# A change to a kernel

A Trainium2 kernel in Tile. Each change is traced through the code before it is run; then its result is given, and at the end why.

## The inputs

From the reference program:

~~~python
D_MODEL = 1024
BATCH = 1
SEQ = 512
DEPTH = 2
HEAD_DIM = 64
EPS = 1e-6
NEG_INF = -1e30
A_HEADS = 8
A_BRANCHES = ((128, 1), (512, 4), (2048, 16))
T5_BUCKETS = 32
T5_MAX_DIST = 1024
B_HEADS = 8
B_Q_RANK = 768
B_KV_RANK = 256
B_NOPE = 64
B_ROPE = 32
B_V = 64
ROPE_BASE = 10000.0
ATTN_BLOCK = 128
C_GROUPS = 8
C_GROUP_W = 64
C_CHUNK = 128
C_WIDTH = C_GROUPS * C_GROUP_W
D_HEADS = 8
GRID_W = 64
NA_ROWS = 8
NA_COLS = 16
FFN_HIDDEN = -(-8 * D_MODEL // (3 * 256)) * 256
A_WIDTH = A_HEADS * HEAD_DIM
D_WIDTH = D_HEADS * HEAD_DIM
EVEN_IN = 3 * A_WIDTH + B_Q_RANK + B_KV_RANK + B_ROPE
EVEN_MIX = A_WIDTH + B_HEADS * B_V
ODD_IN = 2 * C_WIDTH + 3 * D_WIDTH
ODD_MIX = C_WIDTH + D_WIDTH
N_EVEN = (DEPTH + 1) // 2
N_ODD = DEPTH // 2
DEPTH_2 = 1
HEAD_SIZE = 64
D_RWKV = D_MODEL
N_HEADS_RWKV = D_RWKV // HEAD_SIZE
DECAY_RANK = 64
AAA_RANK = 64
GATE_RANK = 128
VRES_RANK = 32
D_CONV = D_MODEL
CONV_WIDTH = 31
D_FF = 4 * D_MODEL
RMS_EPS = 1e-6
LN_EPS = 1e-5
DEPTH_3 = 1
def setup_inputs(seed=0):
    out = dict(first_inputs(seed))
    for name, value in second_inputs(seed + 1).items():
        if name != "x":
            out[name + "_2"] = value
    for name, value in third_inputs(seed + 2).items():
        if name != "x":
            out[name + "_3"] = value
    return out
def setup_inputs(seed=0):
    import zlib
    import numpy as np
    out = dict(_drawn_inputs(seed))
    spreads = {}
    factors = {'w_decay_up_2': 5.265,
     'k_k_2': 2.712,
     'gn_gain_2': 4.637,
     'gn_bias_2': 8.0,
     'conv_b_2': 8.0,
     'conv_ln_gain_2': 4.426,
     'conv_ln_bias_2': 8.0,
     'rel_bias_3': 6.65,
     'norm_mix_g_3': 3.576,
     'm_conv_w_3': 3.237,
     'm_conv_b_3': 200.0,
     'm_norm_g_3': 27.861,
     'da_lambda_3': 8.0,
     'da_norm_g_3': 25.915,
     'norm_ffn_g_3': 4.461,
     'ffn_conv_b_3': 4.79,
     'norm_ple_g_3': 200.0,
     'w_ple_gate_3': 28.744,
     'norm_final_g_3': 24.369,
     'p_3': 8.0,
     'w_ple_3': 8.0}
    for name, (base, spread) in spreads.items():
        noise = np.random.default_rng([zlib.crc32(name.encode()), seed]).standard_normal(out[name].shape)
        drawn = base * np.exp(spread * noise) if base else spread * noise
        out[name] = __import__('jax').numpy.asarray(drawn.astype(out[name].dtype))
    for name, factor in factors.items():
        out[name] = (out[name] * factor).astype(out[name].dtype)
    return out
~~~

## The kernel

This version passes the check below. Parts that the changes do not touch are left out, as marked.

~~~python
import math
from contextlib import ExitStack
import numpy as np
import concourse.bass as bass
import concourse.tile as tile
from concourse import mybir
F32 = mybir.dt.float32
F32R = mybir.dt.float32r
I32 = mybir.dt.int32
AF = mybir.ActivationFunctionType
ALU = mybir.AluOpType
AX = mybir.AxisListType
PSUM = bass.MemoryType.PSUM
T = 512
# ... lines 15 to 19 left out
class Prog:
    def __init__(self, tc, ctx, a, dbg=None):
# ... lines 22 to 30 left out
        self.lo_on = "v"
# ... lines 32 to 51 left out
    def tmp(self, name, parts=128):
        return self.sp.tile([parts, T], F32, tag="tmp", name=name, bufs=3)
# ... lines 54 to 56 left out
        if self.dbg is not None and name in self.dbg:
            ap_or_fn(self.dbg[name])
    def params(self, group, items):
# ... lines 60 to 63 left out
        stages = [self.tmp(f"parst_{group}{i}")[:, 0:128] for i in range(nt)]
# ... lines 65 to 84 left out
    def wsplit(self, n, width, loads, perm=None):
# ... lines 86 to 88 left out
        with self.tc.high_priority():
            raw = self.wp.tile([128, n, width], F32, tag="raw", name="raw")
            for dst, src in loads:
                nc.sync.dma_start(out=dst(raw), in_=src)
            for k in range(0, n, m):
                r = raw[:, k:min(n, k + m), :]
                hi = self.wp.tile([128, min(m, n - k), width], F32R, tag="whi", name="whi", bufs=4)
                lo = self.wp.tile([128, min(m, n - k), width], F32R, tag="wlo", name="wlo", bufs=4)
                parts.append((hi, lo))
                eng = nc.gpsimd if self.lo_on[self.n_slab % len(self.lo_on)] == "p" else nc.vector
# ... lines 99 to 103 left out
    def mm3(self, ps, whi, wlo, xhi, xlo, start, stop):
        nc = self.nc
        first = self.mm(ps, lhsT=whi, rhs=xhi, start=start, stop=False)
        self.mm(ps, lhsT=whi, rhs=xlo, start=False, stop=False)
        self.mm(ps, lhsT=wlo, rhs=xhi, start=False, stop=stop)
        return first
    def mm(self, *a, **k):
        i = self.nc.tensor.matmul(*a, **k)
        if self.rec is not None:
            self.rec.append(i)
        return i
    def tp(self, *a, **k):
        i = self.nc.tensor.transpose(*a, **k)
        if self.rec is not None:
            self.rec.append(i)
        return i
    def seg(self, *name):
        self.rec = None if name == (None,) else self.segs.setdefault(name, [])
    def issue_after(self, ins, earlier):
        self.tc.add_manual_dep(ins.ins, earlier.ins.name,
                               mybir.DependencyInfo(mybir.DependencyClass.NoSync, mybir.DependencyReason.DATA),
                               reason="issue order")
    def queue_after_sum(self, ins, k):
        if self.norm_ins is not None and k == self.norm_k:
            self.issue_after(ins, self.norm_ins)
            self.norm_ins = None
    def slab(self, W, k0, n, ranges, perm=None):
        width = sum(w for _, w in ranges)
        loads, off = [], 0
        for c0, w in ranges:
            loads.append((lambda t, off=off, w=w: t[:, :, off:off + w],
# ... lines 135 to 175 left out
    def split(self, t, c, pool=None, tag="h", gain=None):
        nc = self.nc
        hi, lo = self.hbuf(c, pool, tag)
        if gain is None:
            nc.scalar.copy(hi, t)
            nc.vector.tensor_tensor(out=lo, in0=t, in1=fr(hi), op=ALU.subtract)
        else:
            nc.scalar.activation(out=hi, in_=t, func=AF.Copy, scale=gain)
            self.split_ins = nc.vector.scalar_tensor_tensor(out=lo, in0=t, scalar=gain, in1=fr(hi), op0=ALU.mult, op1=ALU.subtract)
        return hi, lo
    def sqadd(self, ss, t, c, scale=1.0):
        nc = self.nc
        if c == 0:
            nc.scalar.activation(out=ss, in_=t, func=AF.Square, scale=scale)
        else:
            sq = self.sq("sq")
            nc.scalar.activation(out=sq, in_=t, func=AF.Square, scale=scale)
            (nc.gpsimd if c < 4 else nc.vector).tensor_tensor(out=ss, in0=ss, in1=sq, op=ALU.add)
    def sumsq(self, tiles, scale=None, before=None, ends=1):
# ... lines 195 to 200 left out
        for c, t in enumerate(tiles):
            sc = scale(c) if scale else 1.0
            if c < n - ends:
                self.sqadd(ss, t, c, scale=sc)
            else:
                self.nc.scalar.activation(out=last, in_=t, func=AF.Square, scale=sc)
        return [ss, last][:1 + ends]
    def colsum(self, sss, after=None):
# ... lines 209 to 211 left out
        for i, ss in enumerate(sss):
            for b in range(NB):
                first = i == 0 and b == 0
                self.sum_ins = self.mm(ps[:, 0:8] if first else ps[:, b * 2:b * 2 + 2],
                                                lhsT=ss[:, b * 128:(b + 1) * 128],
                                                rhs=self.one_z if first else self.ones[:, 0:2],
                                                start=first, stop=i == len(sss) - 1 and b == NB - 1)
                if after is not None:
                    self.issue_after(self.sum_ins, after)
# ... lines 221 to 260 left out
    def norm_in(self, gain):
        act = {}
        def before(c):
            act[c] = self.split(self.x[c], c, gain=self.col(gain[0], gain[1] + c))
# ... lines 265 to 286 left out
def fm_groups(c0, n, per=4, last=()):
    out, m = [], 0
    sizes = [per] * ((n - sum(last)) // per) + list(last)
    for k in sizes:
        out.append(([(c0 + m * 128, k * 128)], [(m + i, i * 128, 128) for i in range(k)]))
        m += k
    return out
class Block1:
    def attn_pools(self, st):
        tc = self.tc
        self.ap = st.enter_context(tc.tile_pool(name="attn", bufs=1))
        self.app = st.enter_context(tc.tile_pool(name="attnp", bufs=2))
    def attend(self, scores, bias, vt, po):
        nc = self.nc
        for q0 in (0, 2):
            PTs = []
            for e in range(2):
                PT = self.app.tile([128, NB, T // 2], F32, tag="PT", name="PT", bufs=4)
                PTs.append(PT)
                for qb in (q0, q0 + 1):
# ... lines 307 to 311 left out
                    if bias is not None:
                        nc.vector.tensor_tensor_reduce(out=p, in0=ps, in1=bias(e, qb), scale=1.0, scalar=3.0e38,
                                                       op0=ALU.add, op1=ALU.min, accum_out=mn)
                        nc.scalar.activation(out=p, in_=p, func=AF.Exp, scale=-1.0, bias=mn, accum_out=den)
                    else:
                        nc.vector.tensor_reduce(out=mn, in_=ps, axis=AX.X, op=ALU.min)
                        nc.scalar.activation(out=p, in_=ps, func=AF.Exp, scale=-1.0, bias=mn, accum_out=den)
# ... lines 319 to 321 left out
                    else:
                        nc.scalar.activation(out=p, in_=p, func=AF.Copy, scale=den)
# ... lines 324 to 335 left out
    def evac_v(self, v, y):
        nc = self.nc
        def f(b, ps, c0=0):
            nc.scalar.activation(out=v[:, b, c0:c0 + ps.shape[-1]], in_=ps, func=AF.Copy, scale=y[:, b:b + 1])
        return f
    def toeplitz_table(self, tab, onehot, add, nh, name):
# ... lines 342 to 346 left out
        for c in range(0, n, T):
            w = min(T, n - c)
            oh, ad, o = self.tmp("oh")[0:32, 0:w], self.tmp("ad")[0:nh, 0:w], self.tmp("o")[0:nh, 0:w]
# ... lines 350 to 368 left out
    def layer0(self):
        nc, a, tc = self.nc, self.a, self.tc
        with ExitStack() as st:
# ... lines 372 to 374 left out
            W = a["ev_w_in"][0]
# ... lines 376 to 381 left out
            kt = [ap.tile([128, T], F32, name=f"k{h}") for h in range(4)]
# ... lines 383 to 390 left out
            def ev_k(m, ps):
                nc.vector.tensor_tensor(out=kt[m], in0=ps, in1=R, op=ALU.mult)
# ... lines 393 to 399 left out
            def ev_c(m, ps):
                if m == 8:
                    t = self.tmp("kpe")
# ... lines 403 to 405 left out
                t = self.tmp("cq")
                nc.vector.tensor_tensor(out=t, in0=ps, in1=R, op=ALU.mult)
                if m < 6:
                    cq[m] = self.split(t, m, ap, "c", self.col("ev_q_gain", m))
                    self.sqadd(ssq, t, m)
                else:
                    cq[m] = self.split(t, m, ap, "c", self.col("ev_kv_gain", m - 6))
                    self.sqadd(sskv, t, m - 6)
            gr = fm_groups(1536, 8)
            gr.append(([(2560, 32)], [(8, 0, 32)]))
# ... lines 416 to 423 left out
            for m in range(4):
                Th = [self.toeplitz(tabA, 2 * m + e, 127, 896, "toep") for e in range(2)]
                def sc(e, qb, ps):
                    self.mm(ps, lhsT=qz[2 * m + e][:, qb * 128:(qb + 1) * 128], rhs=kt[m], start=True, stop=True)
# ... lines 428 to 430 left out
                mix[m] = self.split(po, m)
            self.dump("a_out", lambda d: [nc.sync.dma_start(out=d[i], in_=fr(mix[i][0])) for i in range(4)])
            qh, kh = {}, {}
            def ev_uq(tid, ps):
# ... lines 435 to 441 left out
                sh = self.tmp("rsh")
                nc.scalar.copy(sh, ps)
                t = self.tmp("rt")
                nc.vector.tensor_tensor(out=t, in0=ps, in1=CR, op=ALU.mult)
                sw = self.tmp("rsw")
# ... lines 447 to 484 left out
            for m in range(4):
# ... lines 486 to 489 left out
                mix[4 + m] = self.split(po, 4 + m)
            self.dump("b_out", lambda d: [nc.sync.dma_start(out=d[i], in_=fr(mix[4 + i][0])) for i in range(4)])
            self.gemm_fm(a["ev_w_out"][0], 4, [mix[4 + i] for i in range(4)], fm_groups(0, 8, last=LAST), self.resid)
    def rope(self, t, C, S):
        nc = self.nc
        sw = self.tmp("kswap")[64:96, :]
# ... lines 496 to 501 left out
    def ffn_swiglu(self, layer, extra=None):
# ... lines 503 to 505 left out
        with self.tc.tile_pool(name="ffn", bufs=1) as fp:
            if extra is not None:
                extra = extra(fp)
            for c0, n in ((0, 12), (12, 10)):
                hid = {}
                part = {}
                def ev(tid, ps):
# ... lines 513 to 515 left out
                    if kind == "g":
                        nc.scalar.activation(out=t, in_=t, func=AF.Silu)
                        part[c] = t
                        if extra is not None and c % 4 == 0:
                            next(extra)
                    else:
                        nc.gpsimd.tensor_tensor(out=t, in0=t, in1=part[c], op=ALU.mult)
                        hid[c] = self.split(t, c, fp, "hid")
                groups = []
                for c in range(0, n, 2):
                    f = (c0 + c) * 128
                    groups.append(([(f, 256), (2816 + f, 256)],
# ... lines 528 to 530 left out
    def layer1(self):
# ... lines 532 to 542 left out
        with ExitStack() as st:
# ... lines 544 to 546 left out
            W = a["od_w_in"][0]
# ... lines 548 to 563 left out
            def ev_vs(b, ps):
                nc.scalar.activation(out=v[:, b, :], in_=ps, func=AF.Gelu_apprx_tanh, scale=y[:, b:b + 1])
# ... lines 566 to 588 left out
            kt = [ap.tile([128, T], F32, name=f"k{h}") for h in range(4)]
# ... lines 590 to 594 left out
            Rn = self.tmp("Rn")
# ... lines 596 to 600 left out
            def ev_k(m, ps):
                nc.vector.tensor_tensor(out=kt[m], in0=ps, in1=R, op=ALU.mult)
            def ev_u(m, ps):
                t = self.tmp("nu")
# ... lines 605 to 610 left out
            for m in range(4):
# ... lines 612 to 617 left out
                t = self.tmp("sg")
# ... lines 619 to 623 left out
                mix[m] = self.split(t, m)
# ... lines 625 to 628 left out
            for h in range(8):
# ... lines 630 to 634 left out
                B = app.tile([128, 3, 8, 32], F32, tag="B", name="B", bufs=2)
                for t in range(3):
                    nc.gpsimd.tensor_tensor(out=B[:, t], in0=U[:, :, 16 - 8 * t:48 - 8 * t],
                                            in1=mask[:, t, :].rearrange("p (a m) -> p a m", m=32), op=ALU.add)
                PTs[h % 2] = []
                for cb, s0 in enumerate((0, 8, 24, 32)):
                    ps = self.ps("s", "ps_s")
                    self.mm(ps[:, 0:256], lhsT=qz[h][:, cb * 128:(cb + 1) * 128],
                                     rhs=kt[h // 2].rearrange("p (a c) -> p a c", c=64)[:, :, s0:s0 + 32], start=True, stop=True)
# ... lines 644 to 646 left out
                    nc.vector.tensor_tensor_reduce(out=p, in0=ps[:, 0:256], in1=B[:, (cb + 1) // 2 if cb < 3 else 2].rearrange("p a m -> p (a m)"),
                                                   scale=1.0, scalar=3.0e38, op0=ALU.add, op1=ALU.min, accum_out=mn)
                    nc.scalar.activation(out=p, in_=p, func=AF.Exp, scale=-1.0, bias=mn, accum_out=den)
# ... lines 650 to 652 left out
                    else:
                        nc.scalar.activation(out=p, in_=p, func=AF.Copy, scale=den)
# ... lines 655 to 658 left out
                    PTs[h % 2].append(PT)
# ... lines 660 to 678 left out
class Block2:
    def ada(self, pool):
# ... lines 681 to 684 left out
        for g in range(6):
# ... lines 686 to 694 left out
            for m0 in range(0, 8, 4):
# ... lines 696 to 698 left out
                nc.vector.tensor_reduce(out=self.mod[:, g * 8 + m0:g * 8 + m0 + 4],
                                        in_=ps.rearrange("p (m c) -> p m c", m=4), axis=AX.X, op=ALU.add)
            gs = slice(g * 8, g * 8 + 8)
            nc.vector.tensor_tensor(out=self.mod[:, gs], in0=self.mod[:, gs], in1=self.col("ada_b_2", g * 8, 8), op=ALU.add)
            yield
    def modulated(self, R, A, sh):
        nc = self.nc
        act = []
        for c in range(8):
            t = self.tmp("h")
# ... lines 709 to 713 left out
            act.append((hi, lo))
        return act
    def double_norm(self, gain, eps1, eps2):
        nc = self.nc
        g2 = self.sp.tile([128, 8], F32, tag="gq", name="g2", bufs=1)
        g = self.col(gain, 0, 8)
        nc.vector.tensor_tensor(out=g2, in0=g, in1=g, op=ALU.mult)
# ... lines 721 to 724 left out
        nc.vector.tensor_copy(e[:, 11:12], g2[:, 7:8])
# ... lines 726 to 728 left out
        with self.tc.high_priority():
            for c in range(8):
                sq = s1 if c == 0 else self.tmp("sqn")
                nc.scalar.activation(out=sq, in_=self.x[c], func=AF.Square)
                if c == 0:
                    nc.vector.tensor_scalar(out=s2, in0=s1, scalar1=g2[:, 0:1], scalar2=None, op0=ALU.mult)
                elif c < 7:
                    nc.vector.tensor_tensor(out=s1, in0=s1, in1=sq, op=ALU.add)
                    nc.vector.scalar_tensor_tensor(out=s2, in0=sq, scalar=g2[:, c:c + 1], in1=s2, op0=ALU.mult, op1=ALU.add)
            for t, r in ((s1, e[:, 1:3]), (s2, e[:, 0:2]), (sq, e[:, 10:12])):
                for b in range(NB):
                    first = t is s1 and b == 0
                    self.mm(ps[:, 0:8] if first else ps[:, b * 2:b * 2 + 2], lhsT=t[:, b * 128:(b + 1) * 128],
                                     rhs=e[:, 1:9] if first else r, start=first, stop=t is sq and b == NB - 1)
# ... lines 743 to 748 left out
        def y1(after):
            w = self.sp.tile([128, NB], F32, tag="rs_v", name="rs_v1")
            self.issue_after(nc.vector.tensor_copy(w, v[:, :, 0]), after)
# ... lines 752 to 760 left out
    def block2(self, act, y1):
        nc, a, tc = self.nc, self.a, self.tc
        W = a["w_in_2"][0]
# ... lines 764 to 767 left out
        with ExitStack() as st:
# ... lines 769 to 776 left out
            rp = rst.enter_context(tc.tile_pool(name="rwkv", bufs=1))
# ... lines 778 to 784 left out
            def ev_low(m, ps):
                xs = self.shift(ps, 24 + m, self.tmp("xs_low"))
                if m == 0:
                    tw = rp.tile([128, T], F32, tag="tw", name="tw")
                    alo = rp.tile([128, T], F32, tag="alo", name="alo")
# ... lines 790 to 806 left out
            self.zC = rp.tile([128, 2, 8, 32], F32, name="zC")
            self.zT = rp.tile([128, 8, 64], F32, name="zT")
# ... lines 809 to 830 left out
                    t = rp.tile([128, 2, T], F32R, tag=("ar", "KB", "VU")[c - 2], name="ya", bufs=2)
# ... lines 832 to 841 left out
                return rp.tile([128, T], F32, tag=("zC", "zT")[i], name="yl") if i < 2 else self.rot("yl")
            def y_load(c):
# ... lines 844 to 849 left out
                else:
                    gt, tag = self.tmp("gt"), None
                nc.sync.dma_start(out=gt, in_=g_d[c])
                yt = low["y7"]
                if c < 7:
                    yt = rp.tile([128, T], F32, tag=tag, name="yl") if tag else self.tmp("yt")
                    nc.sync.dma_start(out=yt, in_=y_d[c])
                return gt, yt
            def y_gate(c0, n):
                glo = low["glo"]
                yl = low["yl"]
                if c0 == 7:
                    yl.append(y_load(7))
                w_of = self.slab(a["w_gate_up_2"][0], 0, 1, [(c0 * 128, n * 128)])
                for c in range(c0, c0 + n):
# ... lines 865 to 867 left out
                    gt, yt = yl[c]
                    nc.vector.scalar_tensor_tensor(out=gt, in0=yt, scalar=self.col("gn_bias_2", c), in1=gt,
# ... lines 870 to 880 left out
                        self.x[c] = rp.tile([128, T], F32, tag=("tw", "alo", "E", "kE")[c - 4], name="xt")
                    nc.sync.dma_start(out=self.x[c], in_=x_d[c])
            def split_z():
                for c in range(8):
                    actm[8 + c] = self.split(z[c], c)
            def filler(f):
                with tc.high_priority(offset=self.fill_offset):
# ... lines 888 to 891 left out
                    elif f[0] == "m":
                        for c in range(int(f[1]), int(f[1]) + int(f[2])):
                            gt = self.tmp("gz")
# ... lines 895 to 897 left out
                        self.gate_tiles(W, act, 8 + int(f[1]), int(f[2]), g_d)
                    elif f[0] == "z":
                        self.gate_tiles(W, act, 8 + int(f[1]), int(f[2]), None, z)
                    elif f[0] == "y" and len(f) == 3:
                        y_gate(int(f[1]), int(f[2]))
                    else:
# ... lines 904 to 922 stand in the diff
                for q in {6: (6, 5, 5, 6, 6), 7: (7, 7, 7)}.get(p, (p, p - 1)):
                    if q >= 0:
                        low["y7"] = next(steps[q])
                if p < 7:
# ... lines 927 to 933 stand in the diff
                    self.rwkv_invert(P)
                if p < 6:
                    end = self.in_turn(p, end)
            self.lo_on = "v"
            self.seg(None)
            late = [i for n, l in self.segs.items() for i in l if (n[0] in ("C", "F") and n[1] > 5) or (n[0] in ("y", "yt") and n[1] >= 5)
                    or (n[0] in ("kn", "kt", "M", "D", "T", "X") and n[1] > 6)]
            for i in late:
                self.issue_after(i, end)
            rst.close()
# ... lines 944 to 958 stand in the diff
            while k < 24 and t >= step * k:
                out += self.segs.get(("C", p, k), [])
                k += 1
            out.append(i)
            t += w
        while k < 24:
            out += self.segs.get(("C", p, k), [])
            k += 1
        for a, b in zip(([end] if end is not None else []) + out, out if end is not None else out[1:]):
            self.issue_after(b, a)
        return out[-1]
    def shift(self, ps, mcol, out):
# ... lines 971 to 973 left out
        nc.scalar.activation(out=pp[:, 1:T + 1], in_=ps, func=AF.Copy, scale=self.col("mu_shift_2", mcol))
# ... lines 975 to 978 left out
        return self.rp.tile([128, T], F32, tag="rot", name=name, bufs=6)
# ... lines 980 to 982 left out
    def rwkv_prep(self, W, act, p, low):
        nc, a, tc, rp = self.nc, self.a, self.tc, self.rp
# ... lines 985 to 995 left out
        self.seg("w", p)
# ... lines 997 to 1007 left out
        for b in range(NB):
            self.mm(ps[:, b * 128:(b + 1) * 128], lhsT=sT[:, b * 128:(b + 1) * 128], rhs=self.tri,
                             start=True, stop=True)
        E = rp.tile([128, 8, 65], F32, tag="E", name="E")
        nc.gpsimd.memset(E[:, :, 0:1], 1.0)
# ... lines 1013 to 1019 stand in the diff
            got[tid] = self.shift(ps, {"r": 0, "k": 8, "v": 16}[tid] + p, self.rot("xs_" + tid))
        self.gemm_fm(W, 0, act, [([(p * 128, 128), (1024 + p * 128, 128), (2048 + p * 128, 128)],
                                  [("k", 128, 128), ("r", 0, 128), ("v", 256, 128)])], ev)
        r, k, v = got["r"], got["k"], got["v"]
        yield
        self.seg("kn", p)
        kk = self.rot("kk")
        nc.scalar.activation(out=kk, in_=k, func=AF.Copy, scale=self.col("k_k_2", p))
        sq = self.rp.tile([128, T], F32, tag="ct", name="kksq", bufs=2)
        nc.scalar.activation(out=sq, in_=k, func=AF.Square, scale=self.col("k_k_2", p))
# ... lines 1030 to 1037 left out
        t = self.rp.tile([128, T], F32, tag="ct", name="ka", bufs=2)
        nc.scalar.activation(out=t, in_=at, func=AF.Identity, scale=self.col("k_a_2", p), bias=self.nka[:, p:p + 1])
        nc.vector.scalar_tensor_tensor(out=k, in0=t, scalar=1.0, in1=k, op0=ALU.add, op1=ALU.mult)
        nc.scalar.copy(c8(sq), y8.unsqueeze(2).to_broadcast([128, 8, 64]))
        self.seg("kt", p)
        ps = self.psp("ps_kt")
# ... lines 1044 to 1049 stand in the diff
                                       op0=ALU.mult, op1=ALU.mult)
        nc.vector.tensor_tensor(out=ar[:, :, 0::3, :], in0=c42(c8(r)), in1=c42(E[:, :, 1:65]), op=ALU.mult)
        nc.gpsimd.tensor_tensor(out=kk, in0=kk, in1=at, op=ALU.mult)
        kE = rp.tile([128, 8, 128], F32, tag="kE", name="kE")
        nc.vector.tensor_tensor(out=kE[:, :, 0:64], in0=c8(k), in1=c8(Ei), op=ALU.mult)
        nc.vector.tensor_tensor(out=kE[:, :, 64:128], in0=c8(kk), in1=c8(Ei), op=ALU.mult)
        MLR = rp.tile([128, 2, 4, 4, 64], F32, tag="MLR", name="MLR", bufs=2)
        arc, MLRc = ar.rearrange("p b (c s) t -> p (b c) (s t)", c=2), MLR.rearrange("p e b (c s) t -> p e (b c) (s t)", c=2)
        self.seg("M", p)
# ... lines 1059 to 1073 left out
        nc.gpsimd.tensor_tensor(out=kE, in0=kE, in1=GC.unsqueeze(2).to_broadcast([128, 8, 128]), op=ALU.mult)
        KB = rp.tile([128, 8, 128], F32, tag="KB", name="KB", bufs=2)
# ... lines 1076 to 1080 left out
        VUz = rp.tile([128, 8 * 128 + 64], F32, tag="VU", name="VU", bufs=2)
        VU = VUz[:, 0:1024].rearrange("p (c m) -> p c m", m=128)
# ... lines 1083 to 1094 left out
        yield dict(p=p, Ld=Ld, ar=arc, KB=KB, VU=VU, MLR=MLR, MLRc=MLRc, GC=GC, bon=bon)
    def cdma(self, **kw):
        self.nc.scalar.dma_start(**kw)
    def rwkv_invert(self, P):
        nc, tc, rp, p = self.nc, self.tc, self.rp, P["p"]
        L = rp.tile([128, 32, 32], F32, tag="uL", name="uL")
        X = rp.tile([128, 8, 32], F32, tag="uX", name="uX")
        nc.gpsimd.memset(X, 0.0)
# ... lines 1103 to 1105 left out
        for h in range(4):
            nc.gpsimd.memset(X.rearrange("p a b -> p (a b)")[h * 32:h * 32 + 32, h:256:36], 1.0)
        nc.gpsimd.memset(L.rearrange("p a b -> p (a b)")[:, 0:1024:33], 1.0)
        tm = rp.tile([128, 576], F32, tag="uT", name="uT")
        M = rp.tile([128, 4, 8, 8], F32, tag="uM", name="uM")
        Lf, Mf = L.rearrange("p s t -> p (s t)"), M.rearrange("p g s t -> p (g s t)")
        def prod(out, x, y, dims):
            n = int(np.prod(dims))
            tv = tm[:, 0:n].rearrange({2: "p (a b) -> p a b", 3: "p (a b c) -> p a b c"}[len(dims)],
                                      **dict(zip("bc", dims[1:])))
            nc.vector.tensor_tensor(out=tv, in0=x, in1=y, op=ALU.mult)
# ... lines 1117 to 1123 stand in the diff
            nc.vector.tensor_tensor(out=tv, in0=st(u, su), in1=st(v, sv), op=ALU.mult)
            nc.vector.tensor_tensor(out=st(o, n1[0][0]), in0=st(o, n1[0][0]), in1=tv, op=ALU.add)
        for x, y in (((0, [0, 4], [1, 4]), (4, [1, 4], [8, 4])), ((4, [0, 4], [1, 4]), (36, [1, 4], [8, 4]))):
            for s in range(4):
                tv = tm[:, s * 64:s * 64 + 64].rearrange("p (g t k) -> p g t k", g=4, t=4)
                nc.vector.tensor_tensor(out=tv, in0=sub(Mf, x[0] + 8 * s, [64, 4], *x[1:]), in1=sub(Mf, y[0], [64, 4], *y[1:]), op=ALU.mult)
            nc.vector.tensor_reduce(out=sub(Mf, 4, [8, 4], [64, 4], [1, 4]),
                                    in_=tm[:, 0:256].rearrange("p (s g t k) -> p s g t k", s=4, g=4, t=4), axis=AX.X, op=ALU.add)
        for g in range(4):
            w = 8 * g
            for j in range(g):
                i0, s0 = 2 * j, 8 * j
                prod(X[:, i0:i0 + 2, w:w + 8], X[:, i0:i0 + 2, s0:w].unsqueeze(2).to_broadcast([128, 2, 8, w - s0]),
                     sub(Lf, 32 * s0 + w, [0, 2], [1, 8], [32, w - s0]), [2, 8, w - s0])
# ... lines 1138 to 1143 stand in the diff
        for e in range(2):
            for blk in range(2):
                o = 64 * e + 32 * blk
                self.cdma(out=DT[o:o + 32, :, 32 * blk:32 * blk + 32],
                          in_=d[e * 8:e * 8 + 8, blk].rearrange("u i h t -> (i h) u t"))
        C, T1 = self.zC, self.zT
        for q in range(2):
            nc.scalar.copy(C[64 * q:64 * q + 32, :, q::2, :], P["MLR"][64:96, :, :, 1 + q, 32:64])
        self.seg("D", p)
# ... lines 1153 to 1155 left out
        D = rp.tile([128, 4, 2, 32], F32, tag="uD", name="D")
        nc.scalar.copy(D, ps.rearrange("p (c e t) -> p c e t", c=4, e=2)[:, :, :, 0:32])
        self.seg("T", p)
        ps = self.ps("i", "ps_T")
        for e in range(2):
            for c in range(8):
                self.mm(ps[64 * e + 32:64 * e + 64, c * 32:(c + 1) * 32], lhsT=C[:, e, c, :],
                                 rhs=D[:, c // 2, e, :], start=True, stop=True)
# ... lines 1164 to 1166 left out
        self.seg("X", p)
# ... lines 1168 to 1175 left out
        X = rp.tile([128, 4, 64], F32, tag="XO", name="XO", bufs=2)
        nc.scalar.copy(X[64:128], DT[0:64, 0::2, :])
        nc.scalar.copy(X[0:64], DT[64:128, 1::2, :])
        P["XT"] = lambda e, c: (DT[64 * e:64 * e + 64, c, :] if e != c % 2 else X[64 * (1 - e):64 * (1 - e) + 64, c // 2, :])
    def rwkv_steps(self, P, y_d):
        nc, rp, p = self.nc, self.rp, P["p"]
        ar, KB, VU, MLR, MLRc, GC, XT = (P[n] for n in ("ar", "KB", "VU", "MLR", "MLRc", "GC", "XT"))
        S = rp.tile([128, 128], F32, tag="S", name="S")
# ... lines 1184 to 1190 left out
        def from_v(c):
            i = self.mm(psP[:, c % 4, :], lhsT=MLRc[:, 0, c], rhs=bass.AP(
                tensor=VU.tensor, offset=VU.offset + 128 * c, ap=[list(VU.ap[0]), [1024 - 128 * c, 2], [1, 64]]), start=True, stop=False)
            if c:
                self.issue_after(i, last[0])
            self.mm(psP[:, c % 4, up], lhsT=MLRc[:, 1, c], rhs=VU[:, c, up], start=False, stop=False)
        self.seg("C", p, 0)
        from_v(0)
        for c in range(8):
            self.seg("C", p, 3 * c)
# ... lines 1201 to 1203 left out
            self.seg("C", p, 3 * c + 1)
# ... lines 1205 to 1208 left out
            self.seg("C", p, 3 * c + 2)
            if c < 7:
                pss = self.ps("st", "ps_s")
                self.mm(pss[:, 0:128], lhsT=KB[:, c, :], rhs=VU[:, c, :], start=True, stop=True)
                for h in halves:
                    nc.vector.scalar_tensor_tensor(out=S[h, h], in0=S[h, h], scalar=GC[h, c:c + 1], in1=pss[h, h],
                                                   op0=ALU.mult, op1=ALU.add)
                from_v(c + 1)
        yield
        self.seg("y", p)
# ... lines 1219 to 1228 left out
        nc.vector.tensor_reduce(out=m8, in_=yv, axis=AX.X, op=ALU.add)
# ... lines 1230 to 1234 left out
        nc.vector.tensor_reduce(out=v8, in_=sq, axis=AX.X, op=ALU.add)
# ... lines 1236 to 1238 left out
        yield
        self.seg("yt", p)
# ... lines 1241 to 1248 left out
        yield y2
    def conv_tiles(self, W, act, c, n, z):
        nc, rp = self.nc, self.rp
        sg = {}
        def ev(tid, ps):
            kind, i = tid
            if kind == "b":
                g = sg[i] = rp.tile([128, T + 30], F32, tag="glu", name="glu", bufs=3)
                nc.gpsimd.memset(g[:, 0:30], 0.0)
                nc.scalar.activation(out=g[:, 30:], in_=ps, func=AF.Sigmoid)
                return
            g = sg[i]
            nc.vector.tensor_tensor(out=g[:, 30:], in0=g[:, 30:], in1=ps, op=ALU.mult)
# ... lines 1262 to 1271 stand in the diff
                nc.gpsimd.tensor_tensor(out=self.zsum, in0=z[0], in1=z[1], op=ALU.add)
            else:
                nc.gpsimd.tensor_tensor(out=self.zsum, in0=self.zsum, in1=z[i], op=ALU.add)
        inv = self.inv_last
        f = 3328 + c * 128
# ... lines 1277 to 1279 left out
    def gate_tiles(self, W, act, g, n, g_d, z=None):
        nc = self.nc
        def ev(m, ps):
            t = self.tmp("gs")
# ... lines 1284 to 1290 left out
    def conv_mean(self, z):
# ... lines 1292 to 1294 left out
        M = self.bcast(m)
        self.zsum = self.sp.tile([128, T], F32, tag="ss", name="zss")
        for c in range(8):
            nc.vector.tensor_tensor(out=z[c], in0=z[c], in1=M, op=ALU.subtract)
            self.sqadd(self.zsum, z[c], c)
    def conv_norm(self, z):
        nc = self.nc
        _, R = self.rstd(self.zsum, 1024, 1e-5, after=self.last_mm)
        for c in range(8):
            nc.vector.tensor_tensor(out=z[c], in0=z[c], in1=R, op=ALU.mult)
            nc.scalar.activation(out=z[c], in_=z[c], func=AF.Silu, scale=self.col("conv_ln_gain_2", c),
                                 bias=self.col("conv_ln_bias_2", c))
        self.dump("yb", lambda d: [nc.sync.dma_start(out=d[i], in_=z[i]) for i in range(8)])
    def ffn_relu2(self):
# ... lines 1309 to 1318 left out
        with self.tc.tile_pool(name="ffn2", bufs=1) as fp:
            for c0, n in ((0, 12), (12, 12), (24, 8)):
                hid = {}
                def ev(c, ps):
# ... lines 1323 to 1325 left out
                    hid[c] = self.split(t, c, fp, "hid")
                self.gemm_fm(a["w_ff_in_2"][0], 0, act, fm_groups(c0 * 128, n), ev)
                self.gemm_fm(a["w_ff_out_2"][0], c0, [hid[c] for c in range(n)], fm_groups(0, 8, last=LAST if c0 == 24 else ()), res)
class Block3:
    def lam(self):
        nc, a = self.nc, self.a
        lv = self.tmp("lv")[:, 0:256].rearrange("p (a b) -> p a b", a=4)
        nc.scalar.dma_start(out=lv.rearrange("p a b -> p (a b)"),
                            in_=a["da_lambda_3"].rearrange("o a b -> o (a b)").to_broadcast([128, 256]))
        pr = self.tmp("lvp")[:, 0:128].rearrange("p (a b) -> p a b", a=2)
        nc.vector.tensor_tensor(out=pr, in0=lv[:, 0::2, :], in1=lv[:, 1::2, :], op=ALU.mult)
        s = self.sp.tile([128, 2], F32, name="lvs", bufs=1)
        nc.vector.tensor_reduce(out=s, in_=pr, axis=AX.X, op=ALU.add)
# ... lines 1339 to 1343 left out
    def conv_taps(self, ps, R, name, wcol, bcol, taps, out, bufs=2):
        nc = self.nc
        pp = self.qp.tile([128, T + taps - 1], F32, tag=name, name=name, bufs=bufs)
        nc.gpsimd.memset(pp[:, 0:taps - 1], 0.0)
        nc.vector.tensor_tensor(out=pp[:, taps - 1:], in0=ps, in1=R, op=ALU.mult)
        nc.scalar.activation(out=out, in_=pp[:, 0:T], func=AF.Identity, scale=wcol(0), bias=bcol)
        for j in range(1, taps):
            nc.vector.scalar_tensor_tensor(out=out, in0=pp[:, j:j + T], scalar=wcol(j), in1=out, op0=ALU.mult, op1=ALU.add)
    def block3_mix(self):
        nc, a, tc = self.nc, self.a, self.tc
        W = a["w_in_3"][0]
# ... lines 1355 to 1360 left out
        act = [self.split(self.x[c], c, gain=gg[:, c:c + 1]) for c in range(8)]
# ... lines 1362 to 1367 left out
        with ExitStack() as st:
            ap = self.ap = self.qp = st.enter_context(tc.tile_pool(name="b3", bufs=1))
# ... lines 1370 to 1376 left out
            kt = [ap.tile([128, T], F32, name=f"dk{h}") for h in range(4)]
# ... lines 1378 to 1380 left out
            def ev_if(m, ps):
                t = self.tmp("mif")
# ... lines 1383 to 1400 left out
            def ev_mv(b, ps):
                nc.scalar.activation(out=mv[:, b, :, 0:128], in_=ps.rearrange("p (h d) -> p h d", h=4), func=AF.Copy,
                                     scale=y12[:, b:b + 1])
# ... lines 1404 to 1408 left out
            def ev_dk(m, ps):
                nc.vector.tensor_tensor(out=kt[m], in0=ps, in1=R12, op=ALU.mult)
            def ev_g(m, ps):
                t = self.tmp("gs3")
# ... lines 1413 to 1422 left out
            fill = {"q": lambda: self.gemm_fm(W, 0, act, fm_groups(2056, 4), ev_dq),
# ... lines 1424 to 1427 left out
            for i, f in enumerate(["q", "k", "v", "0", "1 2", "3", "", ""]):
                if i < 4:
                    hms.append(self.mlstm_head(i, gt, qk, mv, mo))
                else:
                    hds.append(self.diff_head(i - 4, tabD, qz, kt, dv, nlam))
                for n in f.split():
                    with tc.high_priority(offset=self.fill_offset):
                        fill[n]()
            for h in range(4):
                mix[h] = self.split(hms[h], h)
            for h in range(4):
                mix[4 + h] = self.split(hds[h], 4 + h, gain=self.dag[:, h:h + 1])
        with tc.tile_pool(name="b3m", bufs=1) as mp:
            mixed = {}
            hold = {}
            def ev_br(tid, ps):
# ... lines 1444 to 1449 left out
                else:
                    nc.gpsimd.tensor_tensor(out=g, in0=g, in1=hold[c], op=ALU.add)
                    mixed[c] = self.split(g, c, mp, "mx")
# ... lines 1453 to 1458 left out
    def mlstm_gates(self, gt):
# ... lines 1460 to 1465 left out
        nc.scalar.activation(out=t, in_=t, func=AF.Exp, scale=-1.0)
# ... lines 1467 to 1487 left out
        for h in range(4):
            XB = self.bcast(x[:, :, h], ap, "XB")
            for i in range(NB):
# ... lines 1491 to 1493 left out
                if i:
                    m2 = self.sp.tile([128, 2], F32, tag="m2", name="m2")
                    nc.vector.tensor_reduce(out=m2[:, 0:1], in_=XB[:, 0:w - 128], axis=AX.X, op=ALU.max)
                    nc.vector.tensor_reduce(out=m2[:, 1:2], in_=j[:, w - 128:w], axis=AX.X, op=ALU.max)
                    nc.vector.tensor_tensor(out=mx[:, i, h:h + 1], in0=m2[:, 0:1], in1=m2[:, 1:2], op=ALU.max)
                else:
                    nc.vector.tensor_reduce(out=mx[:, i, h:h + 1], in_=j[:, 0:w], axis=AX.X, op=ALU.max)
# ... lines 1501 to 1503 left out
        nc.scalar.activation(out=em, in_=em, func=AF.Exp, scale=-1.0)
        gt.update(x=x, mx=mx, em=em)
    def mlstm_head(self, h, gt, qk, mv, mo):
# ... lines 1507 to 1509 left out
        for j in range(NB):
            w = T - 128 * j
            D = ap.tile([128, T], F32, tag="P", name="mD", bufs=6)
            nc.vector.tensor_tensor(out=D[:, 0:128], in0=MB[:, 128 * j:128 * j + 128], in1=gt["causal"][:, 1, :], op=ALU.add)
            nc.scalar.activation(out=D[:, 0:128], in_=D[:, 0:128], func=AF.Exp, scale=-1.0, bias=gt["x"][:, j, h:h + 1])
            if j < NB - 1:
                nc.scalar.activation(out=D[:, 128:w], in_=MB[:, 128 * (j + 1):], func=AF.Exp, scale=-1.0, bias=gt["x"][:, j, h:h + 1])
            ps = self.ps("s", "ps_qk")
            self.mm(ps[:, 0:w], lhsT=qk[4 + h][:, 128 * j:128 * j + 128], rhs=qk[h][:, 128 * j:], start=True, stop=True)
            nc.vector.scalar_tensor_tensor(out=D[:, 0:w], in0=ps[:, 0:w], scalar=128 ** -0.5, in1=D[:, 0:w], op0=ALU.mult, op1=ALU.mult)
            ws.append(D)
# ... lines 1521 to 1550 left out
    def diff_head(self, h, tab, qz, kt, dv, nlam):
# ... lines 1552 to 1559 left out
        for i in range(NB):
            w = 128 * (i + 1)
            pr = []
            for e in range(2):
                ps = self.ps("s", "ps_s")
                self.mm(ps[:, 0:w], lhsT=qz[2 * h + e][:, i * 128:(i + 1) * 128], rhs=kt[h][:, 0:w], start=True, stop=True)
# ... lines 1566 to 1568 left out
                nc.vector.tensor_tensor_reduce(out=p[:, 0:w], in0=ps[:, 0:w], in1=Th[:, 384 - 128 * i:512], scale=1.0, scalar=3.0e38,
                                               op0=ALU.add, op1=ALU.min, accum_out=mn)
                nc.scalar.activation(out=p[:, 0:w], in_=p[:, 0:w], func=AF.Exp, scale=-1.0, bias=mn, accum_out=den)
# ... lines 1572 to 1574 left out
                pr.append((p, den))
            (p1, d1), (p2, d2) = pr
# ... lines 1577 to 1592 left out
    def ffn_conv(self):
        nc, a = self.nc, self.a
        act, y, R = self.norm_in(("norm_ffn_g_3", 0))
        with self.tc.tile_pool(name="ffn3", bufs=1) as fp:
            self.qp = fp
            for c0, n in ((0, 12), (12, 10)):
                hid = {}
                part = {}
                def ev(tid, ps):
# ... lines 1602 to 1605 left out
                    if kind == "g":
                        nc.scalar.activation(out=t, in_=t, func=AF.Gelu_apprx_tanh)
                        part[c] = t
                    else:
                        nc.gpsimd.tensor_tensor(out=t, in0=t, in1=part[c], op=ALU.mult)
                        hid[c] = self.split(t, c, fp, "hid")
                groups = []
                for c in range(0, n, 2):
                    f = (c0 + c) * 128
                    groups.append(([(2816 + f, 256), (f, 256)],
# ... lines 1616 to 1618 left out
    def ple_in(self, pp):
# ... lines 1620 to 1623 left out
        for c in range(2):
# ... lines 1625 to 1627 left out
            t = self.tmp("pT")
            nc.vector.tensor_copy(t, ps)
            pact.append(self.split(t, c, pp, "p"))
        return pact
    def ple(self, pp, pact):
# ... lines 1633 to 1638 left out
        def ev_g(m, ps):
            t = self.tmp("pg")
# ... lines 1641 to 1645 left out
    def finish(self, dst):
        nc = self.nc
        with self.tc.tile_pool(name="fin", bufs=1) as fp:
            xg, tr = [], {}
            for c in range(8):
                t = fp.tile([128, T], F32, name=f"xg{c}")
                nc.scalar.activation(out=t, in_=self.x[c], func=AF.Copy, scale=self.col("norm_final_g_3", c))
                xg.append(t)
# ... lines 1654 to 1661 left out
            for c0 in (0, 4):
                for b in range(NB):
                    s = slice(c0 * 128, c0 * 128 + T)
                    if b % 2:
                        nc.scalar.activation(out=o[b][:, s], in_=tr[b, c0], func=AF.Copy, scale=y[:, b:b + 1])
# ... lines 1667 to 1737 left out
class Net(Prog, Block1, Block2, Block3):
    def par(self, group, names):
        items = []
        for n in names:
# ... lines 1742 to 1747 left out
            items.append((n, ap, int(np.prod(ap.shape)) // 128))
        self.params(group, items)
    def run(self, out):
        usual = {"s": 2, "t": 1, "o": 1}
        with ExitStack() as st:
# ... lines 1753 to 1757 left out
            self.par("B", PAR_B)
# ... lines 1759 to 1789 left out
~~~

## The check

Each version is built for the chip and then run in the instruction-level simulator with its race detector on. The run must end, and the outputs must be finite and agree with the reference within bounds. A version can fail by a data race, a semaphore race, a deadlock, NaN or inf, wrong values, a read of memory that it has not written, or a refusal by the build. The simulator fills memory that was never written with NaN and refuses most reads of bytes that still belong to an earlier tile. Tile gives a tile its slot at its first write; tiles of one tag take their slots in the order in which the code first writes them, while other ready work may be reordered; a deadlock over slots is found when the kernel is built.

## Change 1, to the kernel above

~~~diff
--- before.py
+++ after.py
@@ -904,19 +904,24 @@
                         {"n": lambda: self.conv_mean(z), "n2": lambda: self.conv_norm(z), "x": reload_x, "s": split_z, "w": lambda: wide_out(range(8, 16), LAST),
                          "p": lambda: (y_glo(), [low["yl"].append(y_load(c)) for c in range(4)]), "q": lambda: [low["yl"].append(y_load(c)) for c in range(4, 6)], "r": lambda: low["yl"].append(y_load(6)),
                          "y7": lambda: (y_gate(7, 1), wide_out([7])), "yw": lambda: wide_out(range(7))}[f]()
-            order = ["c01 g02", "c12", "c31 g22", "c42", "c61 g42", "c71 g62", "h04", "n h44 x p y04 n2 q r y43 m08 s", "x yw y7 w"]
-            self.lo_on = "vpp"
+            order = [("c01", "g02"), ("c11", "c21"), ("c31", "g22"), ("c41", "c51"), ("c61", "g42"), ("c71", "g62"), ("h02", "h22"),
+                     ("n h44 x p y04 n2 q r y43 m08 s", ""), ("x yw y7 w", "")]
+            self.lo_on = "vp"
             self.n_psp = 0
-            def fill(p):
-                self.seg("F", p)
-                for f in order[p + 1].split():
+            self.taps = []
+            def fill(p, part):
+                self.seg("F", p, part)
+                for f in order[p + 1][part].split():
                     filler(f)
             prep = {p: self.rwkv_prep(W, act, p, low) for p in range(8)}
             next(prep[0])
+            next(prep[0])
             P = next(prep[0])
             next(prep[1])
+            next(prep[1])
             self.rwkv_invert(P)
-            fill(-1)
+            fill(-1, 0)
+            fill(-1, 1)
             end, steps = None, {}
             for p in range(8):
                 steps[p] = self.rwkv_steps(P, y_d)
@@ -927,7 +932,10 @@
                     P = next(prep[p + 1])
                 if 0 < p < 6:
                     next(steps[p - 1])
-                fill(p)
+                fill(p, 0)
+                if p < 6:
+                    next(prep[p + 2])
+                fill(p, 1)
                 if p < 6:
                     next(prep[p + 2])
                 if p < 7:
@@ -944,15 +952,11 @@
     def in_turn(self, p, end):
         g = lambda *n: [(i, {"w": 0.25, "G": 0.23, "F": 0.23, "kn": 0.12, "kt": 0.11, "M": 0.1, "D": 0.11, "T": 0.06, "X": 0.06,
                              "y": 0.1, "yt": 0.1}[n[0]]) for i in self.segs.get(n, [])]
-        F, G = g("F", p), g("G", p + 2)
-        cut = lambda l, us: (l[:int(us / 0.23)], l[int(us / 0.23):])
-        f0, F = cut(F, 1.5)
-        f1, F = cut(F, 4.0)
-        f2, F = cut(F, 8.0)
-        f3, F = cut(F, 4.0)
-        G, g2 = G[:-14], G[-14:]
-        B = (g("y", p - 1) + f0 + g("kn", p + 1) + f1 + g("kt", p + 1) + f2 + g("M", p + 1) + f3 + g("yt", p - 1) + F + g("w", p + 2) + G +
-             g("D", p + 1) + g2[:7] + g("T", p + 1) + g2[7:] + g("X", p + 1))
+        cut = lambda l, *us: [l[int(a / 0.23):int(b / 0.23)] for a, b in zip((0,) + us, us + (1e9,))]
+        a0, a1, a2 = cut(g("F", p, 0), 5, 8)
+        b0, b1, b2, b3, b4 = cut(g("F", p, 1), 3, 6, 8.5, 9.8)
+        B = (g("y", p - 1) + a0 + g("M", p + 1) + a1 + g("yt", p - 1) + a2 + g("w", p + 2) + g("G", p + 2) + b0 + g("kn", p + 2) +
+             b1 + g("kt", p + 2) + b2 + g("D", p + 1) + b3 + g("T", p + 1) + b4 + g("X", p + 1))
         step = sum(w for _, w in B) / 24
         out, t, k = [], 0.0, 0
         for i, w in B:
@@ -1013,7 +1017,7 @@
         nc.scalar.activation(out=E[:, :, 1:65], in_=c8(ps), func=AF.Exp)
         Ei = self.rot("Ei")
         nc.scalar.activation(out=Ei, in_=ps, func=AF.Exp, scale=-1.0)
-        GC = rp.tile([128, 8], F32, tag="GC", name="GC", bufs=2)
+        GC = rp.tile([128, 8], F32, tag="GC", name="GC", bufs=3)
         nc.vector.tensor_copy(GC, E[:, :, 64])
         self.seg("G", p)
         def ev(tid, ps):
@@ -1044,6 +1048,7 @@
         for b in range(NB):
             self.tp(ps[:, b * 128:(b + 1) * 128], sq[:, b * 128:(b + 1) * 128], self.ident)
         nc.vector.tensor_tensor(out=kk, in0=kk, in1=ps, op=ALU.mult)
+        yield
         ar = rp.tile([128, 4, 4, 64], F32, tag="ar", name="ar", bufs=2)
         c42 = lambda t: t.rearrange("p (b c) t -> p b c t", c=2)
         nc.vector.scalar_tensor_tensor(out=ar[:, :, 1:3, :], in0=c42(c8(kk)), scalar=-1.0, in1=c42(E[:, :, 0:64]),
@@ -1117,7 +1122,7 @@
             self.inv_last = nc.vector.tensor_reduce(out=out, in_=tv, axis=AX.X, op=ALU.add)
         def sub(t, off, *dims):
             return bass.AP(tensor=t.tensor, offset=t.offset + off, ap=[list(t.ap[0])] + [list(x) for x in dims])
-        nc.vector.tensor_copy(M, sub(Lf, 0, [264, 4], [32, 8], [1, 8]))
+        first = nc.vector.tensor_copy(M, sub(Lf, 0, [264, 4], [32, 8], [1, 8]))
         for (o, n1), (u, su), (v, sv) in (((2, [[1, 2]]), (1, 0), (10, 1)), ((3, [[8, 2]]), (2, 8), (19, 0))):
             tv = tm[:, 0:16].rearrange("p (g b c) -> p g b c", g=4, b=2)
             st = lambda off, s: sub(Mf, off, [64, 4], [36, 2], [s, 2])
@@ -1138,6 +1143,11 @@
             n = 2 * g + 2
             prod(X[:, 0:n, w:w + 8], X[:, 0:n, w:w + 8].unsqueeze(2).to_broadcast([128, n, 8, 8]),
                  sub(Mf, 64 * g, [0, n], [1, 8], [8, 8]), [n, 8, 8])
+        k = len(self.taps) // 2
+        if self.taps:
+            self.issue_after(first, self.taps[k - 1])
+            self.issue_after(self.taps[k], self.inv_last)
+        self.taps = []
         d = tc.dram_tile([16, 2, 8, 4, 32], F32, name=f"dram_DT{p}")
         self.cdma(out=d.rearrange("u b i h t -> h (u b) i t"), in_=X)
         DT = self.zD[p % 2]
@@ -1262,10 +1272,16 @@
             cw = lambda j: self.col("conv_w_2", j * 8 + i)
             nc.scalar.activation(out=z[i], in_=g[:, 0:T], func=AF.Identity, scale=cw(0), bias=self.col("conv_b_2", i))
             for j in range(1, 31):
+                if i % 2:
+                    pr = self.tmp("tap")
+                    nc.scalar.activation(out=pr, in_=g[:, j:j + T], func=AF.Copy, scale=cw(j))
+                    nc.gpsimd.tensor_tensor(out=z[i], in0=z[i], in1=pr, op=ALU.add)
+                    continue
                 tap = nc.vector.scalar_tensor_tensor(out=z[i], in0=g[:, j:j + T], scalar=cw(j), in1=z[i],
                                                      op0=ALU.mult, op1=ALU.add)
                 if j == 1:
                     self.issue_after(tap, inv)
+                self.taps.append(tap)
             if i == 0:
                 self.zsum = self.sp.tile([128, T], F32, tag="ss", name="zs")
             elif i == 1:
~~~

### Trace

1. The diff, hunk by hunk.
 - Hunk 904: `order` becomes nine pairs; `lo_on` becomes "vp"; `self.taps` is new; the fill segments get key `("F", p, part)`; one extra `next` for prep[0] and one for prep[1].
 - Hunk 927: the fill of trip p is split, with `next(prep[p + 2])` after each half.
 - Hunk 944: `in_turn` gets a new PE order, now with `kn` and `kt` of `p + 2` in place of `p + 1`.
 - Hunk 1013: tag "GC" goes from 2 to 3 buffers.
 - Hunk 1044: a new `yield` after the kt transposes.
 - Hunks 1117 and 1138: the first DVE op of `rwkv_invert` is kept, and order edges against `self.taps` are added.
 - Hunk 1262: odd conv tiles run their taps as an ACT product into tag "tmp" and a Pool add; even tiles record their DVE taps.

2. Does each generator still deliver its dict at the right call? The printed yields of `rwkv_prep` are after the G gemm (Y1), the new one after kt (Y2), and the dict (Y3). prep[0] gets three calls, the third into `P`. prep[1] gets two, and `P = next(prep[p + 1])` at p=0 is its third. At p=0 the halves advance prep[2] to Y1 and Y2, and trip 1 takes its dict. At p=5 prep[7] reaches Y1 and Y2; at p=6 it gives its dict. The counts close.

3. Is `order[p + 1]` indexed legally? p runs from -1 to 7, so indices 0 to 8 over nine pairs. Tiles c0 to c7 each occur once: -1 has c0; 0 has c1, c2; 1 has c3; 2 has c4, c5; 3 has c6; 4 has c7. `"".split()` is empty. The branch that decodes "c", "g" and "h" is left out, but only the digits change. Closed.

4. GC with three buffers: GC of p+2 is now written while GC of p (read by the steps) and p+1 are live. Three live tiles, three slots. The growth is 8*4 = 32 bytes per partition.

5. The odd taps. `nc.scalar.activation(out=pr, in_=g[:, j:j + T], func=AF.Copy, scale=cw(j))` reads columns up to 30+512 = 542, the width of glu. `nc.gpsimd.tensor_tensor(out=z[i], in0=z[i], in1=pr, op=ALU.add)` has SBUF operands only; the Trainium skill forbids GpSimd PSUM, which is not touched. pr is written before it is read, under tag "tmp" with 3 slots, and each is freed by its Pool add. Semaphores come from the framework. The sum `zsum` over z[i] follows the Pool add by its data dependence. Values agree with the multiply-add up to rounding.

6. The tap edges around the inversion: can they close a cycle on DVE? For invert(P0), taps is empty, so nothing is added. By invert(P1), c0 and c2 gave 30 each, 60 in all, k=30: `first` after taps[29] (last of c0), taps[30] (first of c2) after `inv_last`. For P2 only c3 ran, so the list is empty. For P3, c4 gives 30, k=15. For P4, c6 gives 30, likewise. The edge `self.issue_after(tap, inv)` names the inversion that precedes, so it points backward. The c2 gemm's evacuations (sigmoid, product) come before the taps and do not wait for them. This closes.

7. `cut` in `in_turn`: for `cut(g("F", p, 0), 5, 8)` the pairs are (0,5), (5,8), (8,1e9), three lists; the other has five. The weights look up n[0], still "F". The keys match `self.seg("F", p, part)`. It unpacks correctly.

8. The PE order itself. In trip p, B is y(p-1), a0, M(p+1), a1, yt(p-1), a2, w(p+2), G(p+2), b0, kn(p+2), b1, kt(p+2), b2, D(p+1), b3, T(p+1), b4, X(p+1), mixed with C(p). `for a, b in zip(...)` then makes each entry of `out` wait for the one before it, and `return out[-1]` is the `end`. First trip, p=0: kn(2) and kt(2) are chained; prep[1]'s kn and kt were issued before any chain. Middle, p=3: kn(5), kt(5). Last, p=5, since the call is under `if p < 6`: kn(7), kt(7) go into the chain, ahead of D(6), T(6), X(6), and `end` is the last entry.

9. Who else orders kn(7) and kt(7)? After the loop stands code that no hunk touches: `late = [...]` with `n[0] in ("kn", "kt", "M", "D", "T", "X") and n[1] > 6`, then `for i in late: self.issue_after(i, end)`. In the old code the last chain used `g("kn", p + 1)` and `g("kt", p + 1)`, that is 6, so kn(7) and kt(7) were outside every chain and the edge was sound. Is kt(7) now both in a chain and in `late`? `self.seg("kt", p)` with p=7 opens list ("kt", 7), and the four `self.tp(ps[:, b * 128:(b + 1) * 128], ...)` append to it through `self.rec.append(i)`. n[1] = 7 > 6, so all four are in `late`.

10. Do they exist when the chain is formed? Trip 5 calls `next(prep[7])` twice before `in_turn(5, end)`, and Y2 lies after those transposes, so `self.segs.get(("kt", 7), [])` holds four. Could `end` be one of them? No: b2, D(6), T(6) and X(6) follow, and `seg("T", 6)` alone has 16 matmuls. So end waits through the chain for kt(7), and kt(7) waits by `issue_after(i, end)` for end.

11. Does anything break the loop? `end` is not reassigned after p=5, because trips 6 and 7 skip `in_turn`. The edges are NoSync on one engine, hence order edges for the scheduler: neither kt(7) nor end can be placed first. It holds on every schedule.

12. Remaining place: tag "rot" with six slots now holds kk across the new yield. Lines that name some of its users, in the y stages too, are left out, so no verdict comes from there.

13. Weighing. Taps, counts, widths and indices close. The certain fault is the cycle of order edges between kt(7) (any kn(7) matmuls as well) and the end of chain 5. It arises at build scheduling, before any value is computed. The forecast is a deadlock.

Verdict before the run: it deadlocks (chance of passing: 4 in 100).

### Result

The version deadlocked.

~~~text
DeadlockException: Deadlock detected!
Tile yl_16686 (needed by I-16687, InstDMACopy from kernel.py::882) is waiting for a slot of tag 'zC' of pool 'rwkv' (bufs=1); all of that tag's slots are held by zC_10964.
Tile yl_16688 (needed by I-16689, InstDMACopy from kernel.py::882) is waiting for a slot of tag 'zT' of pool 'rwkv' (bufs=1); all of that tag's slots are held by zT_10965.
Tile S_16216 (needed by I-16217, InstMemset from kernel.py::1194) is waiting for a slot of tag 'S' (without tag= or offset=, a tile's tag is its name) of pool 'rwkv' (bufs=1); all of that tag's slots are held by S_15540.
Tile xt_16698 (needed by I-16699, InstDMACopy from kernel.py::882) is waiting for a slot of tag 'E' of pool 'rwkv' (bufs=1); all of that tag's slots are held by E_15857.
Tile VU_16463 (needed by I-16464, InstMemset from kernel.py::1088) is waiting for a slot of tag 'VU' (without tag= or offset=, a tile's tag is its name) of pool 'rwkv' (bufs=2); all of that tag's slots are held by VU_14962, VU_15730.
Tile xt_17174 (needed by I-17175, InstDMACopy from kernel.py::882) is waiting for a slot of tag 'tw' of pool 'rwkv' (bufs=1); all of that tag's slots are held by yl_16710.
Tile xt_17176 (needed by I-17177, InstDMACopy from kernel.py::882) is waiting for a slot of tag 'alo' of pool 'rwkv' (bufs=1); all of that tag's slots are held by yl_16714.
Tile whi_16540 (needed by I-16542, InstTensorCopy from kernel.py::101) is waiting for a slot of tag 'whi' (without tag= or offset=, a tile's tag is its name) of pool 'weights' (bufs=4); all of that tag's slots are held by whi_16006, whi_16010, whi_16040, whi_16044.
Tile ar_16413 (needed by I-16415, InstTensorTensor from kernel.py::1056) is waiting for a slot of tag 'ar' (without tag= or offset=, a tile's tag is its name) of pool 'rwkv' (bufs=2); all of that tag's slots are held by ar_14912, ar_15680.
[cut]
~~~

## Trying a fix

Steps 9 to 11 found it. In the cut message, S_16216 waits behind S_15540 (bufs=1) and ar_16413 behind ar_14912 and ar_15680: likely recurrence 5 never finishes. Only `late` should release kn(7) and kt(7), since the chain already orders both.

~~~diff
--- before.py
+++ after.py
@@ -946,5 +946,5 @@
             self.seg(None)
             late = [i for n, l in self.segs.items() for i in l if (n[0] in ("C", "F") and n[1] > 5) or (n[0] in ("y", "yt") and n[1] >= 5)
-                    or (n[0] in ("kn", "kt", "M", "D", "T", "X") and n[1] > 6)]
+                    or (n[0] in ("M", "D", "T", "X") and n[1] > 6)]
             for i in late:
                 self.issue_after(i, end)
~~~

Chain 5 already orders kn(7) and kt(7), so dropping them from `late` removes the cycle and leaves neither unordered; M, D, T and X of 7 stand in no chain and keep their edge. The main risk is trip 6: both y stages of 5 and 6 come before the dict of prep[7], which now holds kk in tag "rot" as well. Its users are partly left out, so a hidden slot deadlock remains possible; a pass is somewhat more likely. Chance of passing: 64 in 100.

The patched version passed the check.

The run confirms that the two families in `late` were the fault; the patched version was not run on a chip. It cures the fault for the check and gives up no part of the change: chain 5 still orders kn(7) and kt(7). The feared slot deadlock in trip 6, which rested partly on left-out users of "rot", did not show. The run does not test each hunk alone, nor the edge on kn(7) apart from the one on kt(7). The printed part of the message names slot waits only; that the order edges lie behind them follows from the code and from the pass.

## Why change 1 failed

The rule is the code's own: an instruction that a chain places ahead of its `end` must not be ordered after that `end`. Before the change, `g("kn", p + 1)` and `g("kt", p + 1)` stopped at 6 in the last call, so kn(7) and kt(7) stood in no chain, and the edge from `late` was the only printed issue-order edge that tied them to chain 5. Moving them to `p + 2` put both into chain 5 ahead of its `end`, so the same edge closed a cycle.

On a chip. The build stops while the instructions are being ordered, so no program exists and nothing reaches a chip.

The trace in hindsight. The forecast was right. Steps 8 to 11 decided it.

Step 8 says more than the code shows in "prep[1]'s kn and kt were issued before any chain": the second `next(prep[1])` does run before the first chain, but that is the order in which code is written; on the PE queue no printed issue-order edge places them ahead of the chain of trip 0.

The patched version differs only in the `late` condition, so its pass shows that what steps 2, 3, 5, 6 and 7 examined is harmless to the check. It also answers step 12, which rested on left-out lines: tag "rot" causes no failure there. Step 9's remark on kn(7) rested partly on left-out lines; kt(7) alone suffices.

To carry over. When a change moves a stage of instructions into another trip of an explicit issue-order chain, check every other place that adds order edges for that stage, above all a tail list selected by index after the last chain, for an edge in the opposite direction.
